# A change to a kernel

A Trainium2 kernel in Tile. Each change is traced through the code before it is run; then its result is given, and at the end why.

## The inputs

From the reference program:

~~~python
D_MODEL = 1024
BATCH = 1
SEQ = 256
DEPTH = 1
HEAD_DIM = 64
ROPE_THETA = 10000.0
NORM_EPS = 1e-6
NEG = -1e30
NSA_HEADS = 12
NSA_KV_GROUPS = 3
NSA_HPG = NSA_HEADS // NSA_KV_GROUPS
CMP_BLOCK = 32
CMP_STRIDE = 16
CMP_HIDDEN = 256
SLC_BLOCK = 64
SLC_TOPK = 16
WIN_SIZE = 512
SLC_Q_BLOCK = 64
WIN_Q_BLOCK = 128
DIL_PAIRS = ((128, 1), (512, 4), (2048, 16))
DIL_GROUPS = len(DIL_PAIRS)
DIL_HPG = 4
DIL_HEADS = DIL_GROUPS * DIL_HPG
DIL_NKEYS = max(w // d + 1 for w, d in DIL_PAIRS)
DIL_Q_BLOCK = 128
D_FF = 4 * D_MODEL
Q_A_COLS = NSA_HEADS * HEAD_DIM
KV_A_COLS = NSA_KV_GROUPS * HEAD_DIM
GATE_A_COLS = 3 * NSA_HEADS
QKV_B_COLS = DIL_HEADS * HEAD_DIM
IN_SIZES = (Q_A_COLS, KV_A_COLS, KV_A_COLS, KV_A_COLS, KV_A_COLS, KV_A_COLS, KV_A_COLS,
            GATE_A_COLS, QKV_B_COLS, QKV_B_COLS, QKV_B_COLS, D_MODEL, D_MODEL)
IN_COLS = sum(IN_SIZES)
SPLIT_POINTS = tuple(int(c) for c in np.cumsum(IN_SIZES)[:-1])
_drawn_inputs = setup_inputs
def setup_inputs(seed: int = 0) -> dict:
    key = jax.random.key(seed)
    ks = jax.random.split(key, 21)
    L = DEPTH
    def nrm(k, shape, scale):
        return scale * jax.random.normal(k, shape, jnp.float32)
    def gain(k, n):
        return 1.0 + 0.02 * jax.random.normal(k, (L, n), jnp.float32)
    return {
        "x": jax.random.normal(ks[0], (BATCH, SEQ, D_MODEL), jnp.float32),
        "norm1_g": gain(ks[1], D_MODEL),
        "w_in": nrm(ks[2], (L, D_MODEL, IN_COLS), D_MODEL ** -0.5),
        "q_norm_a": gain(ks[3], HEAD_DIM),
        "k_norm_cmp": gain(ks[4], HEAD_DIM),
        "k_norm_slc": gain(ks[5], HEAD_DIM),
        "k_norm_win": gain(ks[6], HEAD_DIM),
        "cmp_k_pos": nrm(ks[7], (L, CMP_BLOCK, HEAD_DIM), 0.2),
        "cmp_k_w1": nrm(ks[8], (L, CMP_BLOCK * HEAD_DIM, CMP_HIDDEN), (CMP_BLOCK * HEAD_DIM) ** -0.5),
        "cmp_k_w2": nrm(ks[9], (L, CMP_HIDDEN, HEAD_DIM), CMP_HIDDEN ** -0.5),
        "cmp_v_pos": nrm(ks[10], (L, CMP_BLOCK, HEAD_DIM), 0.2),
        "cmp_v_w1": nrm(ks[11], (L, CMP_BLOCK * HEAD_DIM, CMP_HIDDEN), (CMP_BLOCK * HEAD_DIM) ** -0.5),
        "cmp_v_w2": nrm(ks[12], (L, CMP_HIDDEN, HEAD_DIM), CMP_HIDDEN ** -0.5),
        "q_norm_b": gain(ks[13], HEAD_DIM),
        "k_norm_b": gain(ks[14], HEAD_DIM),
        "w_o_a": nrm(ks[15], (L, Q_A_COLS, D_MODEL), Q_A_COLS ** -0.5),
        "w_o_b": nrm(ks[16], (L, DIL_HPG * HEAD_DIM, D_MODEL), (DIL_HPG * HEAD_DIM) ** -0.5),
        "w_out": nrm(ks[17], (L, D_MODEL, D_MODEL), D_MODEL ** -0.5),
        "norm2_g": gain(ks[18], D_MODEL),
        "w_up": nrm(ks[19], (L, D_MODEL, D_FF), D_MODEL ** -0.5),
        "w_down": nrm(ks[20], (L, D_FF, D_MODEL), D_FF ** -0.5),
    }
def setup_inputs(seed=0):
    import zlib
    import numpy as np
    out = dict(_drawn_inputs(seed))
    spreads = {}
    factors = {'norm1_g': 8.0,
     'q_norm_a': 8.0,
     'k_norm_cmp': 21.825,
     'k_norm_slc': 8.0,
     'k_norm_win': 8.0,
     'cmp_k_pos': 4.916,
     'q_norm_b': 8.0,
     'k_norm_b': 8.0,
     'norm2_g': 9.471,
     'cmp_v_pos': 6.636}
    for name, (base, spread) in spreads.items():
        noise = np.random.default_rng([zlib.crc32(name.encode()), seed]).standard_normal(out[name].shape)
        drawn = base * np.exp(spread * noise) if base else spread * noise
        out[name] = __import__('jax').numpy.asarray(drawn.astype(out[name].dtype))
    for name, factor in factors.items():
        out[name] = (out[name] * factor).astype(out[name].dtype)
    return out
~~~

## The kernel

This version passes the check below.

~~~python
from contextlib import ExitStack
import concourse.bass as bass
import concourse.tile as tile
from concourse import mybir
from concourse._compat import with_exitstack
F32 = mybir.dt.float32
F32R = mybir.dt.float32r
BF16 = mybir.dt.bfloat16
AF = mybir.ActivationFunctionType
OP = mybir.AluOpType
AX = mybir.AxisListType
PSUM = bass.MemoryType.PSUM
S = 256
D_MODEL = 1024
DH = 64
EPS = 1e-6
NT = 2
NCMP = 15
CHUNKS = [("kv_c", 384), ("kv_s", 384), ("kv_w", 420), ("q_a0", 384), ("q_a1", 384),
          ("q_b0", 384), ("k_b0", 384), ("v_b0", 384), ("q_b1", 384), ("k_b1", 384), ("v_b1", 384)]
GATE_UNITS = 10
OB_AHEAD = 2
POOL_LO_END = 90
MASK_COLS = 272 + 144 + 384 + 768
D = {"qk": 1.4, "sm": 4, "pv": 1.6, "dqk": 1, "dsm": 2, "rope": 10, "turn": 0.8, "kvc": 1.5, "most": 3,
     "pool_lo": 5, "wbufs": 5, "ahead": 4, "extra": 18, "rbufs": 4, "copy": 3, "man": 0, "gpool": 0, "vpool": 1, "spool": 0, "phib": 3,
     "warm": 8, "cz": 4, "ch": 1, "ck": 4, "kneed": None}
PIECE = 840
def f(ap):
    return ap.bitcast(F32)
class Order:
    def __init__(self):
        self.clock = 0.0
        self.tasks = []
        self.events = set()
    def pe(self, us):
        self.clock += us
    def add(self, gen, delay=0.0):
        self.tasks.append([gen, self.clock + delay, None])
    def ready(self, t):
        if t[2] is not None:
            if t[2] not in self.events:
                return False
            t[2] = None
        return t[1] <= self.clock
    def step(self, t):
        r = next(t[0], self)
        if r is self:
            self.tasks.remove(t)
        elif isinstance(r, str):
            t[2] = r
        else:
            t[1] = self.clock + r
    def run_ready(self, most):
        for _ in range(most):
            t = next((t for t in self.tasks if self.ready(t)), None)
            if t is None:
                return
            self.step(t)
    def force(self):
        live = [t for t in self.tasks if t[2] is None or t[2] in self.events]
        assert live, [t[2] for t in self.tasks]
        t = min(live, key=lambda t: t[1])
        self.clock = max(self.clock, t[1])
        t[2] = None
        self.step(t)
    def pump(self, filler, most=2):
        for r in filler:
            if isinstance(r, str):
                while r not in self.events:
                    self.force()
            self.run_ready(most)
    def drain(self):
        while self.tasks:
            self.force()
@with_exitstack
def hybrid_layer(ctx: ExitStack, tc: tile.TileContext, A, out, dbg=None):
    nc = tc.nc
    const = ctx.enter_context(tc.tile_pool(name="const", bufs=1))
    raw_p = ctx.enter_context(tc.tile_pool(name="raw", bufs=D["rbufs"]))
    w_p = ctx.enter_context(tc.tile_pool(name="w", bufs=D["wbufs"]))
    big = ctx.enter_context(tc.tile_pool(name="big", bufs=1))
    tok = ctx.enter_context(tc.tile_pool(name="tok", bufs=2))
    att = ctx.enter_context(tc.tile_pool(name="att", bufs=2))
    ps = ctx.enter_context(tc.tile_pool(name="ps", bufs=2, space=PSUM))
    if D.get("man",1): ctx.enter_context(tc.manual_schedule(engines={mybir.EngineType.PE}))
    od = Order()
    pe = od.pe
    def t8(shape, dt, name):
        return big.tile(shape, dt, name=name, tag="t8", bufs=5)
    def n6(shape, dt, name):
        return big.tile(shape, dt, name=name, tag="n6", bufs=8)
    def bank(name, tag, bufs, dt=F32):
        return ps.tile([128, 512], dt, name=name, tag="bank", bufs=8)
    def acc_bank():
        return bank("acc", "acc", 2)
    def tp_bank(dt=F32):
        return bank("tp", "tp", 2, dt)
    pieces = []
    def halves(src, n):
        return [src[:, c:c + n] for c in range(0, src.shape[1], n)]
    def chunk_plan(c):
        name, n = CHUNKS[c]
        return [p for u in range(2) for p in halves(A[name][u], 2 * n)]
    def cell_plan(a, b):
        return [p for u in range(a, b) for p in halves(A["cells"][u], 768)]
    for c in range(3):
        pieces += chunk_plan(c)
    cw = [A["cw1"][:, c:min(8192, c + 768)] for c in range(0, 8192, 768)]
    for i in range(2):
        for q, p in enumerate(chunk_plan(3 + i)):
            pieces.append(p)
            pieces += [cw[n // 3] for n in range(i * 16 + q * 4, i * 16 + q * 4 + 4) if n % 3 == 0]
    pieces += cell_plan(0, GATE_UNITS)
    for c in range(5, len(CHUNKS)):
        pieces += chunk_plan(c)
    pieces += cell_plan(GATE_UNITS, 64)
    raws, parts = [], []
    taken = [0]
    def load_to(n):
        while len(raws) < min(n, len(pieces)):
            src = pieces[len(raws)]
            raw = raw_p.tile([128, PIECE], F32, name="raw", tag="raw")
            if len(raws) < 4:
                q = len(raws)
                nc.sync.dma_start(xk[:, :, q * 256:(q + 1) * 256], A["xk"][:, :, q * 256:(q + 1) * 256])
            nc.sync.dma_start(raw[:, :src.shape[1]], src)
            raws.append(raw)
    def split_to(n):
        most = min(n, len(pieces))
        while len(parts) < most:
            n = len(parts)
            load_to(n + 1)
            m = pieces[n].shape[1]
            src = raws[n][:, :m]
            if n < D["extra"] and n % 5 == 3:
                hi = att.tile([128, PIECE], F32R, name="wh", tag="P", bufs=4)
                lo = att.tile([128, PIECE], F32R, name="wl", tag="P", bufs=4)
            elif n < D["extra"] and n % 5 == 4:
                w = t8([128, 2, PIECE], F32R, "w2")
                hi, lo = w[:, 0], w[:, 1]
            else:
                hi = w_p.tile([128, PIECE], F32R, name="wh", tag="wh")
                lo = w_p.tile([128, PIECE], F32R, name="wl", tag="wl")
            nc.scalar.copy(hi[:, :m], src)
            p = D["pool_lo"]
            eng = nc.gpsimd if p and 4 <= n < POOL_LO_END and n % p == p - 1 else nc.vector
            eng.tensor_sub(lo[:, :m], src, f(hi[:, :m]))
            parts.append((hi, lo))
    def weights():
        i = taken[0]
        taken[0] += 1
        split_to(i + 1 + min(D["ahead"] + (3 if i < D["extra"] - 4 else 0), 1 + i))
        load_to(len(parts) + D["rbufs"])
        return parts[i]
    left = [0, None]
    def cell():
        if left[0] % 6 == 0:
            left[1] = weights()
        c = left[0] % 6 * 128
        left[0] += 1
        return [w[:, c:c + 128] for w in left[1]]
    ident = const.tile([128, 128], F32, name="ident")
    nc.sync.dma_start(ident, A["ident"])
    g12 = const.tile([128, 16], F32, name="g12")
    nc.sync.dma_start(g12, A["g12"])
    xk = t8([128, 2, 1024], F32, "xk")
    load_to(4)
    gr = n6([128, 2, 6, 64], F32, "gr")
    gsrc = A["gr"]
    nc.sync.dma_start(gr.rearrange("p a b c -> p (a b c)"),
                      bass.AP(tensor=gsrc.tensor, offset=gsrc.offset, ap=[[0, 128], [1, 768]]))
    rope = n6([128, NT, 2, 64], F32, "rope")
    nc.sync.dma_start(rope, A["rope"])
    ropec = const.tile([48, 2, 64], F32, name="ropec")
    nc.sync.dma_start(ropec, A["ropec"])
    posT = const.tile([128, 2, 16], F32, name="posT")
    nc.sync.dma_start(posT, A["posT"])
    cw2 = const.tile([128, 2, 2, 64], F32, name="cw2")
    nc.sync.dma_start(cw2, A["cw2"])
    rowm = const.tile([128, 1], F32, name="rowm")
    nc.sync.dma_start(rowm, A["rowm"])
    mask = const.tile([128, MASK_COLS], BF16, name="mask")
    nc.sync.dma_start(mask, A["mask"])
    identb = const.tile([128, 128], BF16, name="identb")
    nc.sync.dma_start(identb, A["identb"])
    nhalf = const.tile([128, 16], F32, name="nhalf")
    nc.gpsimd.memset(nhalf, -0.5)
    ones = const.tile([128, 128], F32, name="ones")
    nc.gpsimd.memset(ones, 1.0)
    warm = acc_bank()
    for i in range(D["warm"]):
        nc.tensor.matmul(warm[:, 0:128], ones, ones, start=True, stop=True)
    hT = [t8([128, 8, S], F32R, f"hT{i}") for i in range(2)]
    def turn_x(k):
        pt = tp_bank()
        for t in range(NT):
            nc.tensor.transpose(pt[:, t * 128:(t + 1) * 128], xk[:, t, k * 128:(k + 1) * 128], ident)
        nc.scalar.activation(hT[0][:, k], pt[:, 0:S], AF.Copy, scale=g12[:, k:k + 1])
        nc.vector.scalar_tensor_tensor(hT[1][:, k], pt[:, 0:S], g12[:, k:k + 1], f(hT[0][:, k]),
                                       op0=OP.mult, op1=OP.subtract)
    rs = const.tile([128, NT], F32, name="rs")
    idr = const.tile([128, 128], F32R, name="idr")
    ropeg = {}
    def setup():
        ss = const.tile([128, NT], F32, name="ss")
        for t in range(NT):
            junk = att.tile([128, 1024], F32, name="junk", tag="P", bufs=4)
            nc.scalar.activation(junk, xk[:, t], AF.Square, scale=1.0 / 32.0, accum_out=ss[:, t:t + 1])
        nc.vector.tensor_scalar(ss, ss, EPS, None, op0=OP.add)
        nc.gpsimd.tensor_tensor(rs, ss, nhalf[:, 0:NT], op=OP.pow)
        nc.vector.tensor_copy(idr, ident)
        for kind in (1, 2, 0, 3, 4):
            tab = const.tile([128, NT, 2, 64], F32, name=f"ropeg{kind}")
            for i in range(2):
                nc.gpsimd.tensor_mul(tab[:, :, i], rope[:, :, i],
                                     gr[:, i, kind][:, None, :].to_broadcast([128, NT, 64]))
            ropeg[kind] = tab
        tab = const.tile([48, 2, 64], F32, name="ropeg5")
        nc.gpsimd.tensor_mul(tab, ropec, gr[0:48, :, 5])
        ropeg[5] = tab
    def proj(n, post, need=None, first=False):
        acc = [acc_bank() for _ in range(NT)]
        for i in range(4):
            if first and i == 0:
                for k in range(2):
                    turn_x(k)
            hi, lo = weights()
            if first and i < 3:
                turn_x(2 * i + 2)
                turn_x(2 * i + 3)
            for t in range(NT):
                o = acc[t][:, :n]
                ts = slice(t * 128, (t + 1) * 128)
                for kk in range(2):
                    k = i * 2 + kk
                    c = slice(kk * n, (kk + 1) * n)
                    nc.tensor.matmul(o, hT[0][:, k, ts], hi[:, c], start=k == 0, stop=False)
                    nc.tensor.matmul(o, hT[0][:, k, ts], lo[:, c], start=False, stop=False)
                    nc.tensor.matmul(o, hT[1][:, k, ts], hi[:, c], start=False, stop=k == 7)
                pe(6 * n / 2400)
                if i == 3:
                    if t == 0 and need:
                        yield need
                    y = tok.tile([128, 420], F32, name="y", tag="y", bufs=3)
                    nc.scalar.activation(y[:, :n], o, AF.Copy, scale=rs[:, t:t + 1])
                    od.add(post(t, y))
                yield 0
    def normrope(y, h, kind, t, sumscale, eps):
        n = h * 64
        sq = tok.tile([128, 384], F32, name="sq", tag="sq", bufs=1)
        nc.scalar.activation(sq[:, :n], y, AF.Square, scale=sumscale)
        st = tok.tile([128, 2, 8], F32, name="st", tag="st", bufs=4)
        nc.vector.tensor_reduce(st[:, 0, :h], sq[:, :n].rearrange("p (h d) -> p h d", d=64), axis=AX.X, op=OP.add)
        nc.vector.tensor_scalar(st[:, 0, :h], st[:, 0, :h], eps, None, op0=OP.add)
        nc.gpsimd.tensor_tensor(st[:, 1, :h], st[:, 0, :h], nhalf[:, :h], op=OP.pow)
        tab = ropeg[kind]
        y4 = y.rearrange("p (h a d) -> p h a d", a=2, d=32)
        t2 = tok.tile([128, 384], F32, name="t2", tag="t2", bufs=1)
        s4 = tab[:, t, 1].rearrange("p (a d) -> p a d", a=2)
        for a in range(2):
            nc.gpsimd.tensor_mul(t2[:, :n].rearrange("p (h a d) -> p h a d", a=2, d=32)[:, :, a],
                                 y4[:, :, 1 - a], s4[:, None, a].to_broadcast([128, h, 32]))
        t1 = tok.tile([128, 384], F32, name="t1", tag="t1")
        nc.vector.tensor_mul(t1[:, :n].rearrange("p (h d) -> p h d", d=64),
                             y.rearrange("p (h d) -> p h d", d=64),
                             tab[:, t, 0][:, None, :].to_broadcast([128, h, 64]))
        nc.vector.tensor_add(t1[:, :n], t1[:, :n], t2[:, :n])
        v = t1[:, :n].rearrange("p (h d) -> p h d", d=64)
        nc.vector.tensor_mul(v, v, st[:, 1, :h][:, :, None].to_broadcast([128, h, 64]))
        return v
    copies = [0]
    def evac_copy(dst, src):
        copies[0] += 1
        if copies[0] % D["copy"]:
            nc.scalar.copy(dst, src)
        else:
            nc.vector.tensor_copy(dst, src)
    def turn(dst, src, m):
        pt = tp_bank(F32R)
        for i in range(m):
            nc.tensor.transpose(pt[:, i * 128:(i + 1) * 128], src[:, i].rearrange("p a d -> p (a d)"), idr)
        evac_copy(dst, f(pt[:, :m * 128]).rearrange("p (h c) -> p h c", c=128))
        pe(m * 0.11)
    def q_out(v, t, qd):
        ql = tok.tile([128, 6, 2, 64], F32R, name="ql", tag="qk", bufs=3)
        nc.scalar.copy(ql[:, :, 0], v)
        nc.vector.tensor_sub(ql[:, :, 1], v, f(ql[:, :, 0]))
        yield D["rope"]
        for a in range(0, 6, 3):
            turn(qd[:, a:a + 3, t * 128:(t + 1) * 128], ql[:, a:a + 3], 3)
            yield D["turn"]
    def k_out(v, h, dst):
        kd = [tok.tile([128, 6, 2, 64], F32R, name=f"kd{i}", tag="qk", bufs=3) for i in range(2)]
        vb = v[:, :, None, :].to_broadcast([128, h, 2, 64])
        nc.scalar.copy(kd[0][:, :h], vb)
        nc.vector.tensor_sub(kd[1][:, :h], vb, f(kd[0][:, :h]))
        yield D["rope"]
        for i in range(2):
            for a in range(0, h, 3):
                turn(dst(i, a), kd[i][:, a:a + 3], 3)
                yield D["turn"]
    def v_out(vt, y3):
        nc.scalar.copy(vt[:, :, 0], y3)
        (nc.gpsimd if D["vpool"] else nc.vector).tensor_sub(vt[:, :, 1], y3, f(vt[:, :, 0]))
    st_ = {}
    vC = const.tile([16, 3, 2, 64], F32R, name="vC")
    gates = const.tile([128, NT, 12, 3], F32, name="gates")
    KCOL = {(1, 0): 128, (1, 1): 0, (2, 0): 256, (2, 1): 400}
    def post_kvc(t, y):
        yield D["kvc"]
        for i in range(2):
            pt = tp_bank()
            for g in range(3):
                c = i * 192 + g * 64
                nc.tensor.transpose(pt[0:64, g * 128:(g + 1) * 128], y[:, c:c + 64], ident)
            pe(0.33)
            v = pt[0:64, 0:384].rearrange("p (g a b) -> p b g a", g=3, b=2)
            kv = st_["kvT"][i]
            nc.scalar.copy(kv[0:64, :, t * 64:(t + 1) * 64], v[:, 0])
            nc.vector.tensor_copy(kv[64:128, :, t * 64:(t + 1) * 64], v[:, 1])
            if t == 1:
                make_blk(i)
                od.events.add(f"blk{i}")
            yield 0.3
    def make_blk(i):
        b32 = att.tile([128, 16, 3, 16], F32, name="b32", tag="P", bufs=4)
        nc.gpsimd.memset(b32[:, :, :, 15], 0.0)
        src = st_["kvT"][i].rearrange("p g (c i) -> p i g c", i=8)
        for ih in range(2):
            nc.gpsimd.tensor_add(b32[:, ih * 8:(ih + 1) * 8, :, 0:15], src[:, :, :, ih:ih + 15],
                                 posT[:, i, ih * 8:(ih + 1) * 8][:, :, None, None].to_broadcast([128, 8, 3, 15]))
        bt = n6([128, 2, 16, 48], F32R, "blk")
        b3 = b32.rearrange("p i g c -> p i (g c)")
        nc.scalar.copy(bt[:, 0], b3)
        nc.vector.tensor_sub(bt[:, 1], b3, f(bt[:, 0]))
        st_[f"blk{i}"] = bt
    def cmp_mlp(i):
        yield f"blk{i}"
        blk = st_[f"blk{i}"]
        acc = bank("hacc", "pv", 1)
        o = acc[0:48, 0:256]
        for ii in range(16):
            n = i * 16 + ii
            if n % 3 == 0:
                st_["cw"] = weights()
            hi, lo = [w[:, n % 3 * 256:(n % 3 + 1) * 256] for w in st_["cw"]]
            nc.tensor.matmul(o, blk[:, 0, ii], hi, start=ii == 0, stop=False)
            nc.tensor.matmul(o, blk[:, 0, ii], lo, start=False, stop=False)
            nc.tensor.matmul(o, blk[:, 1, ii], hi, start=False, stop=ii == 15)
            pe(0.32)
            if ii % 2:
                yield 0
        z = n6([128, 256], F32, "z")[0:48]
        nc.scalar.copy(z, o)
        od.add(cmp_post(i, z))
    def cmp_post(i, z):
        a = tok.tile([48, 256], F32, name="za", tag="t1")
        nc.scalar.activation(a, z, AF.Square)
        nc.vector.tensor_scalar(a, a, 0.044715, 1.0, op0=OP.mult, op1=OP.add)
        nc.vector.tensor_mul(a, a, z)
        nc.scalar.activation(a, a, AF.Tanh, scale=0.7978845608028654)
        nc.vector.scalar_tensor_tensor(z, a, 1.0, z, op0=OP.add, op1=OP.mult)
        yield D["cz"]
        pt = tp_bank()
        for k in range(2):
            nc.tensor.transpose(pt[:, k * 48:(k + 1) * 48], z[:, k * 128:(k + 1) * 128], ident[0:48, 0:48])
        pe(0.2)
        hid = tok.tile([128, 2, 48], F32, name="hid", tag="hid", bufs=2)
        nc.scalar.activation(hid, pt[:, 0:96].rearrange("p (k c) -> p k c", k=2), AF.Copy, scale=0.5)
        yield D["ch"]
        po = tp_bank()
        if i == 0:
            for k in range(2):
                nc.tensor.matmul(po[0:48, 0:64], hid[:, k], cw2[:, 0, k], start=k == 0, stop=k == 1)
            pe(0.25)
            kc = tok.tile([48, 64], F32, name="kc", tag="hid", bufs=2)
            nc.scalar.copy(kc, po[0:48, 0:64])
            t1 = tok.tile([48, 2, 64], F32, name="kc1", tag="t1")
            st = tok.tile([48, 2], F32, name="kcs", tag="kcs", bufs=1)
            nc.scalar.activation(t1[:, 0], kc, AF.Square, scale=0.125, accum_out=st[:, 0:1])
            nc.vector.tensor_scalar(st[:, 0:1], st[:, 0:1], EPS, None, op0=OP.add)
            nc.gpsimd.tensor_tensor(st[:, 1:2], st[:, 0:1], nhalf[0:48, 0:1], op=OP.pow)
            tab = ropeg[5]
            nc.vector.tensor_mul(t1[:, 0], kc, tab[:, 0])
            for h in range(2):
                nc.vector.tensor_mul(t1[:, 1, h * 32:(h + 1) * 32], kc[:, (1 - h) * 32:(2 - h) * 32],
                                     tab[:, 1, h * 32:(h + 1) * 32])
            nc.vector.tensor_add(t1[:, 0], t1[:, 0], t1[:, 1])
            nc.vector.tensor_scalar(t1[:, 0], t1[:, 0], st[:, 1:2], None, op0=OP.mult)
            kd = [tok.tile([48, 2, 64], F32R, name=f"kcd{j}", tag=f"kcd{j}", bufs=1) for j in range(2)]
            vb = t1[:, 0][:, None, :].to_broadcast([48, 2, 64])
            nc.scalar.copy(kd[0], vb)
            nc.vector.tensor_sub(kd[1], vb, f(kd[0]))
            yield D["ck"]
            pt = tp_bank(F32R)
            for j in range(2):
                nc.tensor.transpose(pt[:, j * 48:(j + 1) * 48], kd[j].rearrange("p a d -> p (a d)"), idr[0:48, 0:48])
            pe(0.2)
            for j in range(2):
                nc.scalar.copy(st_["kT"][j][:, :, 384:400],
                               f(pt[:, j * 48:(j + 1) * 48]).rearrange("p (g c) -> p g c", g=3))
        else:
            for g in range(3):
                for k in range(2):
                    nc.tensor.matmul(po[0:16, g * 64:(g + 1) * 64], hid[:, k, g * 16:(g + 1) * 16], cw2[:, 1, k],
                                     start=k == 0, stop=k == 1)
            pe(0.7)
            y3 = po[0:16, 0:192].rearrange("p (g d) -> p g d", g=3)
            nc.scalar.copy(vC[:, :, 0], y3)
            nc.vector.tensor_sub(vC[:, :, 1], y3, f(vC[:, :, 0]))
        od.events.add(f"cmp{i}")
    def post_kv(kind):
        def run(t, y):
            v_out(st_["vSW"][:, kind - 1, t], y[:, 192:384].rearrange("p (g d) -> p g d", g=3))
            if kind == 2:
                gt = gates[:, t].rearrange("p h c -> p (h c)")
                nc.scalar.activation(gt, y[:, 384:420], AF.Exp, scale=-1.0)
                nc.vector.tensor_scalar(gt, gt, 1.0, None, op0=OP.add)
                nc.vector.reciprocal(gt, gt)
                if t == 0:
                    nc.vector.tensor_scalar(gates[:, 0, :, 0], gates[:, 0, :, 0], rowm, None, op0=OP.mult)
            v = normrope(y[:, 0:192], 3, kind, t, 0.125, EPS)
            off = KCOL[kind, t]
            yield from k_out(v, 3, lambda i, a: st_["kT"][i][:, a:a + 3, off:off + 128])
            od.events.add(f"k{kind}{t}")
        return run
    def post_q(kind, qd, name):
        def run(t, y):
            v = normrope(y[:, 0:384], 6, kind, t, 1.0, 64 * EPS)
            yield from q_out(v, t, qd(), )
            od.events.add(f"{name}{t}")
        return run
    def transpose_p(srcs, rows):
        n = len(srcs) * 128
        pt = tp_bank()
        for i, s in enumerate(srcs):
            nc.tensor.transpose(pt[0:rows, i * 128:(i + 1) * 128], s, ident)
        pe(0.11 * len(srcs))
        hi = att.tile([128, 512], F32R, name="phi", tag="phi", bufs=D["phib"])
        lo = att.tile([128, 512], F32R, name="plo", tag="plo", bufs=D["phib"])
        nc.scalar.copy(hi[0:rows, :n], pt[0:rows, :n])
        nc.vector.tensor_sub(lo[0:rows, :n], pt[0:rows, :n], f(hi[0:rows, :n]))
        return hi[0:rows, :n], lo[0:rows, :n]
    def pv(o, v, hi, lo, start, stop):
        nc.tensor.matmul(o, v[:, 0], hi, start=start, stop=False)
        nc.tensor.matmul(o, v[:, 0], lo, start=False, stop=False)
        nc.tensor.matmul(o, v[:, 1], hi, start=False, stop=stop)
        pe(hi.shape[1] * 3 / 2400)
    def store_y(o, npair, ncol, k0, c0):
        ov = o.rearrange("p (a b c) -> p b a c", b=2, c=ncol)
        y = st_["y"][:, k0:k0 + npair, c0:c0 + ncol]
        nc.scalar.copy(y[0:64], ov[:, 0])
        nc.vector.tensor_copy(y[64:128], ov[:, 1])
    def split_y(k0, k1):
        for k in range(k0, k1, 2):
            y = st_["y"][:, k:k + 2]
            nc.scalar.copy(st_["yT"][0][:, k:k + 2], y)
            nc.vector.tensor_sub(st_["yT"][1][:, k:k + 2], y, f(st_["yT"][0][:, k:k + 2]))
    def qk(o, q, ks, masks):
        for j in range(2):
            nc.tensor.matmul(o, q, ks[j], start=j == 0, stop=False)
        for n, (a, b, m) in enumerate(masks):
            nc.tensor.matmul(o[:, a:b], identb, mask[:, m:m + b - a], start=False, stop=n == len(masks) - 1)
        pe(o.shape[1] * 2.5 / 2400)
    def nsa(g, t):
        b = 2 * g + t
        if b >= 1:
            yield f"nsa_qk{b - 1}"
        if b >= 2:
            yield f"nsa{b - 2}"
        for e in (f"k1{t}", f"k2{t}", f"qa{g * 4 // 6}{t}", f"qa{(g * 4 + 3) // 6}{t}", "cmp0"):
            yield e
        PP = [att.tile([128, 2, 528], F32, name="P", tag="P", bufs=4) for _ in range(2)]
        nm = att.tile([128, 4, 3], F32, name="nm", tag="nm", bufs=2)
        den = att.tile([128, 4, 3], F32, name="den", tag="den", bufs=2)
        w = 256 if t else 128
        kT = [p[:, g] for p in st_["kT"]]
        def q(r):
            h = g * 4 + r
            return st_["qa"][h // 6][:, h % 6, t * 128:(t + 1) * 128]
        def expo(r, seg, src, dst):
            nc.scalar.activation(dst, src, AF.Exp, bias=nm[:, r, seg:seg + 1], scale=1.0,
                                 accum_out=den[:, r, seg:seg + 1])
        def negmax(dst, src, axis=AX.X):
            nc.vector.tensor_reduce(dst, src, axis=axis, op=OP.max, negate=True)
        for pair in range(2):
            P = PP[pair]
            r0 = pair * 2
            if t == 0:
                for r in (r0, r0 + 1):
                    sp = bank("sp", "s", 3)
                    qk(sp[:, 0:272], q(r), [k[:, 128:400] for k in kT], [(0, 272, 0)])
                    negmax(nm[:, r, 1:3], sp[:, 0:256].rearrange("p (s k) -> p s k", s=2))
                    negmax(nm[:, r, 0:1], sp[:, 256:272])
                    expo(r, 1, sp[:, 0:128], P[:, r % 2, 0:128])
                    expo(r, 2, sp[:, 128:256], P[:, r % 2, 128:256])
                    expo(r, 0, sp[:, 256:272], P[:, r % 2, 512:528])
                    yield D["qk"]
            else:
                sa = bank("sa", "s", 3)
                for r in (r0, r0 + 1):
                    o = sa[:, r % 2 * 256:(r % 2 + 1) * 256]
                    qk(o, q(r), [k[:, 0:256] for k in kT], [(0, 128, 0)])
                negmax(nm[:, r0:r0 + 2, 1], sa.rearrange("p (h k) -> p h k", h=2))
                for r in (r0, r0 + 1):
                    expo(r, 1, sa[:, r % 2 * 256:(r % 2 + 1) * 256], P[:, r % 2, 0:256])
                yield D["qk"]
                for r in (r0, r0 + 1):
                    sp = bank("sp", "s", 3)
                    qk(sp[:, 0:272], q(r), [k[:, 256:528] for k in kT], [(128, 272, 272)])
                    s2 = sp[:, 0:288].rearrange("p (b k) -> p b k", b=2)[:, :, 0:128]
                    negmax(nm[:, r, 2:3], s2, AX.XY)
                    negmax(nm[:, r, 0:1], sp[:, 128:144])
                    expo(r, 2, s2, P[:, r % 2, 256:512].rearrange("p (b k) -> p b k", b=2))
                    expo(r, 0, sp[:, 128:144], P[:, r % 2, 512:528])
                    yield D["qk"]
            rr = slice(r0, r0 + 2)
            nc.vector.reciprocal(den[:, rr], den[:, rr])
            nc.vector.tensor_mul(den[:, rr], den[:, rr], gates[:, t, g * 4 + r0:g * 4 + r0 + 2])
            if D["spool"]:
                nc.gpsimd.tensor_mul(P[:, :, 0:w], P[:, :, 0:w], den[:, rr, 1:2].to_broadcast([128, 2, w]))
            else:
                for r in (r0, r0 + 1):
                    nc.vector.tensor_scalar(P[:, r % 2, 0:w], P[:, r % 2, 0:w], den[:, r, 1:2], None, op0=OP.mult)
            nc.gpsimd.tensor_mul(P[:, :, w:2 * w], P[:, :, w:2 * w], den[:, rr, 2:3].to_broadcast([128, 2, w]))
            nc.gpsimd.tensor_mul(P[:, :, 512:528], P[:, :, 512:528], den[:, rr, 0:1].to_broadcast([128, 2, 16]))
        od.events.add(f"nsa_qk{b}")
        yield D["sm"]
        yield "cmp1"
        if b:
            yield f"nsa{b - 1}"
        vS, vW = st_["vSW"][:, 0], st_["vSW"][:, 1]
        segs = [(0, vS[:, 0, g], 128), (128, vW[:, 0, g], 128)]
        if t:
            segs = [(0, vS[:, 1, g], 128), (128, vS[:, 0, g], 128), (256, vW[:, 0, g], 128), (384, vW[:, 1, g], 128)]
        segs.append((512, vC[:, g], 16))
        o = None
        prev = None
        for n, (c, v, rows) in enumerate(segs):
            cur = transpose_p([PP[r // 2][:, r % 2, c:c + rows] for r in range(4)], rows)
            if prev:
                if o is None:
                    o = bank("pvo", "pv", 1)[0:64]
                pv(o, prev[1], *prev[0], n == 1, False)
            prev = (cur, v)
            yield D["pv"]
        pv(o, prev[1], *prev[0], False, True)
        store_y(o, 2, 128, 2 * g, t * 128)
        od.events.add(f"nsa{b}")
    def post_dk(half):
        def run(t, y):
            v = normrope(y[:, 0:384], 6, 4, t, 0.125, EPS)
            yield from k_out(v, 6, lambda i, a: st_[f"dk{half}"][i][:, a:a + 3, t * 128:(t + 1) * 128])
            od.events.add(f"dk{half}{t}")
        return run
    def post_dv(half):
        def run(t, y):
            v_out(st_[f"dv{half}"][:, t], y[:, 0:384].rearrange("p (h d) -> p h d", d=64))
            od.events.add(f"dv{half}{t}")
            return
            yield
        return run
    def dil(half):
        for e in [f"{n}{half}{t}" for n in ("dq", "dk", "dv") for t in range(NT)]:
            yield e
        yield "nsa5"
        if half:
            yield "dil0"
        dq, dk, dv = st_[f"dq{half}"], st_[f"dk{half}"], st_[f"dv{half}"]
        po = bank("dpo", "pv", 1)
        PS = []
        for sl in range(2):
            P = [att.tile([128, 1 + t, 384], F32, name=f"P{t}", tag="P", bufs=4) for t in range(2)]
            PS.append(P)
            for t in range(NT):
                n = t + 1
                nm = att.tile([128, 4], F32, name="dnm", tag="dnm", bufs=2)
                den = att.tile([128, 4], F32, name="dden", tag="dden", bufs=2)
                sps = []
                for kt in range(n):
                    sp = bank("dsp", "s", 3)[:, 0:384]
                    sps.append(sp)
                    for g in range(3):
                        h = sl * 3 + g
                        for j in range(2):
                            nc.tensor.matmul(sp[:, g * 128:(g + 1) * 128], dq[:, h, t * 128:(t + 1) * 128],
                                             dk[j][:, h, kt * 128:(kt + 1) * 128], start=j == 0 and g == 0, stop=False)
                    c = 416 + (t + kt) * 384
                    nc.tensor.matmul(sp, identb, mask[:, c:c + 384], start=False, stop=True)
                    pe(0.6)
                    nc.vector.tensor_reduce(nm[:, kt:kt + 1], sp, axis=AX.X, op=OP.max, negate=True)
                if t:
                    nc.vector.tensor_tensor(nm[:, 0:1], nm[:, 0:1], nm[:, 1:2], op=OP.min)
                for kt in range(n):
                    nc.scalar.activation(P[t][:, kt], sps[kt], AF.Exp, bias=nm[:, 0:1], scale=1.0,
                                         accum_out=den[:, kt:kt + 1])
                if t:
                    nc.vector.tensor_add(den[:, 0:1], den[:, 0:1], den[:, 1:2])
                nc.vector.reciprocal(den[:, 2:3], den[:, 0:1])
                nc.vector.tensor_scalar(P[t], P[t], den[:, 2:3], None, op0=OP.mult)
                yield D["dqk"]
        yield D["dsm"]
        prev = None
        for sl in range(2):
            P = PS[sl]
            for g in range(3):
                c = slice(g * 128, (g + 1) * 128)
                cur = transpose_p([P[0][:, 0, c], P[1][:, 0, c], P[1][:, 1, c]], 128)
                if prev:
                    dpv(po, dv, *prev)
                prev = (cur, sl, g)
                yield D["pv"]
        dpv(po, dv, *prev)
        store_y(po[0:64], 1, 256, 6 + half, 0)
        od.events.add(f"dil{half}")
    def dpv(po, dv, p, sl, g):
        hi, lo = p
        h = sl * 3 + g
        o = po[0:64, sl * 256:(sl + 1) * 256]
        pv(o, dv[:, 0, h], hi[:, 0:256], lo[:, 0:256], g == 0, False)
        pv(o[:, 128:256], dv[:, 1, h], hi[:, 256:384], lo[:, 256:384], False, g == 2)
    def kts(a):
        return [[p[:, k] for k in range(8)] for p in a]
    def mm3(o, a, k, start, stop):
        hi, lo = cell()
        nc.tensor.matmul(o, hi, a[0][k], start=start, stop=False)
        nc.tensor.matmul(o, hi, a[1][k], start=False, stop=False)
        nc.tensor.matmul(o, lo, a[0][k], start=False, stop=stop)
        pe(0.32)
    rb = const.tile([128, S], F32, name="rb")
    def make_rb():
        dgs = []
        for t in range(NT):
            dg = tok.tile([128, 128], F32, name="dg", tag="t2", bufs=1)
            nc.vector.tensor_scalar(dg, ident, rs[:, t:t + 1], None, op0=OP.mult)
            yield 1.5
            pb = tp_bank()
            nc.tensor.matmul(pb[:, 0:128], ones, dg, start=True, stop=True)
            pe(0.22)
            nc.scalar.copy(rb[:, t * 128:(t + 1) * 128], pb[:, 0:128])
    def gate_proj(j0, j1):
        if j0 == 0:
            st_["sg"] = [t8([128, 4, 2, S], F32, f"sg{i}") for i in range(2)]
        for j in range(j0, j1):
            acc = acc_bank()
            for k in range(8):
                mm3(acc[:, 0:S], kts(hT), k, k == 0, k == 7)
                if k in (2, 5):
                    yield 0
            v = st_["sg"][j // 8][:, j // 2 % 4, j % 2]
            if D["gpool"]:
                nc.scalar.copy(v, acc[:, 0:S])
                nc.gpsimd.tensor_mul(v, v, rb)
            else:
                nc.vector.tensor_mul(v, acc[:, 0:S], rb)
            yield 0
    def oa_proj():
        yield "nsa5"
        st_["yT"] = [t8([128, 8, S], F32R, f"yT{i}") for i in range(2)]
        split_y(0, 6)
        yield "dil0"
        st_["ma"] = [t[:, k] for t in [n6([128, 4, S], F32, f"ma{i}") for i in range(2)] for k in range(4)]
        for j in range(8):
            acc = acc_bank()
            for k in range(6):
                mm3(acc[:, 0:S], kts(st_["yT"]), k, k == 0, k == 5)
                if k == 2:
                    yield 0
            nc.scalar.copy(st_["ma"][j], acc[:, 0:S])
            yield 0
    def pump(g):
        od.pump(g, D["most"])
    kv = n6([128, 2, 3, 128], F32, "kvT")
    st_["kvT"] = [kv[:, 0], kv[:, 1]]
    def start():
        g = proj(384, post_kvc, first=True)
        yield next(g)
        setup()
        yield from g
    pump(start())
    st_["kT"] = [n6([128, 3, 528], F32R, f"kT{i}") for i in range(2)]
    st_["vSW"] = n6([128, 2, NT, 3, 2, 64], F32R, "vSW")
    pump(proj(384, post_kv(1)))
    pump(proj(420, post_kv(2)))
    od.add(make_rb())
    st_["qa"] = [n6([128, 6, S], F32R, f"qa{i}") for i in range(2)]
    st_["y"] = t8([128, 8, S], F32, "y")
    def zipped(i):
        a = proj(384, post_q(0, lambda: st_["qa"][i], f"qa{i}"))
        b = cmp_mlp(i)
        yield next(b)
        for _ in range(4):
            for g in (a, a, b, b):
                r = next(g, None)
                if r is not None:
                    yield r
        for g in (a, b):
            yield from g
    pump(zipped(0))
    for g in range(3):
        for t in range(NT):
            od.add(nsa(g, t))
    for half in range(2):
        od.add(dil(half))
    pump(zipped(1))
    def dil_proj(half):
        st_[f"dq{half}"] = n6([128, 6, S], F32R, f"dq{half}")
        pump(proj(384, post_q(3, lambda: st_[f"dq{half}"], f"dq{half}")))
        st_[f"dk{half}"] = [n6([128, 6, S], F32R, f"dk{half}{i}") for i in range(2)]
        pump(proj(384, post_dk(half), D["kneed"]))
        st_[f"dv{half}"] = n6([128, NT, 6, 2, 64], F32R, f"dv{half}")
        pump(proj(384, post_dv(half), "nsa5"))
    GJ = GATE_UNITS * 12 // 8
    pump(gate_proj(0, GJ))
    dil_proj(0)
    dil_proj(1)
    pump(gate_proj(GJ, 16))
    pump(oa_proj())
    od.drain()
    split_y(6, 8)
    sg = st_["sg"]
    for h in range(4):
        v = sg[h // 2][:, h % 2 * 2:h % 2 * 2 + 2]
        nc.scalar.activation(v, v, AF.Sigmoid)
    mcells = [t[:, k] for t in [n6([128, 6, S], F32R, f"mT{i}") for i in range(3)] for k in range(6)]
    mT = [mcells[0:16:2], mcells[1:16:2]]
    x1 = t8([128, 8, S], F32, "x1")
    nc.sync.dma_start(x1, A["xT"])
    h2 = [t8([128, 8, S], F32R, f"h2{i}") for i in range(2)]
    sq = att.tile([128, 2, S], F32, name="sqs", tag="P", bufs=4)
    def ob(j):
        acc = acc_bank()
        for k in range(2):
            mm3(acc[:, 0:S], kts(st_["yT"]), 6 + k, k == 0, k == 1)
        mm = tok.tile([128, 2, S], F32, name="mm", tag="y", bufs=3)
        nc.gpsimd.tensor_mul(mm[:, 0], st_["ma"][j], sg[j // 4][:, j % 4, 0])
        nc.vector.tensor_mul(mm[:, 1], acc[:, 0:S], sg[j // 4][:, j % 4, 1])
        nc.vector.tensor_add(mm[:, 0], mm[:, 0], mm[:, 1])
        nc.scalar.copy(mT[0][j], mm[:, 0])
        nc.vector.tensor_sub(mT[1][j], mm[:, 0], f(mT[0][j]))
    def residual(j, acc):
        nc.vector.tensor_add(x1[:, j], acc[:, 0:S], x1[:, j])
        nc.scalar.activation(h2[0][:, j], x1[:, j], AF.Copy, scale=g12[:, 8 + j:9 + j])
        nc.vector.scalar_tensor_tensor(h2[1][:, j], x1[:, j], g12[:, 8 + j:9 + j], f(h2[0][:, j]),
                                       op0=OP.mult, op1=OP.subtract)
        if j == 0:
            nc.gpsimd.tensor_mul(sq[:, 0], x1[:, j], x1[:, j])
        else:
            nc.gpsimd.tensor_mul(sq[:, 1], x1[:, j], x1[:, j])
            nc.gpsimd.tensor_add(sq[:, 0], sq[:, 0], sq[:, 1])
    for j in range(OB_AHEAD):
        ob(j)
    accs = [acc_bank() for _ in range(6)]
    for k in range(8):
        for j in range(6):
            mm3(accs[j][:, 0:S], mT, k, k == 0, k == 7)
        if k + OB_AHEAD < 8:
            ob(k + OB_AHEAD)
    for j in range(6):
        residual(j, accs[j])
    for j in (6, 7):
        acc = acc_bank()
        for k in range(8):
            mm3(acc[:, 0:S], mT, k, k == 0, k == 7)
        residual(j, acc)
    uT = [[], []]
    for i in range(10):
        n = 6 if i < 8 else 8
        ut = (n6 if i < 8 else t8)([128, n, S], F32R, f"u{i}")
        for k in range(n):
            uT[k % 2].append(ut[:, k])
    rb2 = const.tile([128, S], F32, name="rb2")
    for j in range(32):
        acc = acc_bank()
        for k in range(8):
            mm3(acc[:, 0:S], kts(h2), k, k == 0, k == 7)
        r = tok.tile([128, S], F32, name="r", tag="t1")
        nc.scalar.activation(r, acc[:, 0:S], AF.Relu)
        nc.gpsimd.tensor_mul(r, r, r)
        nc.scalar.copy(uT[0][j], r)
        nc.vector.tensor_sub(uT[1][j], r, f(uT[0][j]))
        if j == 3:
            pb = tp_bank()
            nc.tensor.matmul(pb[:, 0:S], ones, sq[:, 0], start=True, stop=True)
            nc.vector.tensor_scalar(rb2, pb[:, 0:S], 1.0 / D_MODEL, EPS, op0=OP.mult, op1=OP.add)
            nc.vector.reciprocal(rb2, rb2)
    for j in range(8):
        acc = acc_bank()
        for k in range(32):
            mm3(acc[:, 0:S], uT, k, k == 0, k == 31)
        o = tok.tile([128, S], F32, name="o", tag="y", bufs=3)
        nc.vector.tensor_mul(o, acc[:, 0:S], rb2)
        nc.vector.tensor_add(o, o, x1[:, j])
        nc.sync.dma_start(out[:, j], o)
def _constants(np):
    import ml_dtypes
    half = DH // 2
    ex = -np.arange(half, dtype=np.float32) / np.float32(half)
    inv = np.power(10000.0, ex.astype(np.float64)).astype(np.float32)
    def table(pos):
        ang = (np.asarray(pos, np.float32)[:, None] * inv[None, :]).astype(np.float64)
        c, s = np.cos(ang).astype(np.float32), np.sin(ang).astype(np.float32)
        return np.stack([np.concatenate([c, c], 1), np.concatenate([-s, s], 1)], 1)
    rope = table(np.arange(S)).reshape(NT, 128, 2, 64).transpose(1, 0, 2, 3)
    cend = np.arange(NCMP) * 16 + 31
    ropec = np.zeros((3, 16, 2, 64), np.float32)
    ropec[:, :NCMP] = table(cend)[None]
    t = np.arange(S)
    low = np.float32(-1e30)
    def m(ok):
        return np.where(ok, np.float32(0), low)
    key = np.arange(S)
    d = t[:, None] - key[None, :]
    causal = d >= 0
    ce = np.concatenate([cend, [1 << 20]])
    cm = ce[None, :] <= t[:, None]
    dil = [causal & (d <= 128), causal & (d % 4 == 0), causal & (d % 16 == 0)]
    cols = [m(causal[:128, :128]), m(causal[:128, :128]), m(cm[:128]), m(cm[128:]), m(causal[:128, :128])]
    for a, b in ((0, 0), (1, 0), (1, 1)):
        for g in range(3):
            cols.append(m(dil[g][a * 128:(a + 1) * 128, b * 128:(b + 1) * 128]))
    mask = np.concatenate(cols, 1).astype(ml_dtypes.bfloat16)
    return {
        "rope": rope, "ropec": ropec.reshape(48, 2, 64), "mask": mask,
        "ident": np.eye(128, dtype=np.float32), "identb": np.eye(128).astype(ml_dtypes.bfloat16),
        "rowm": (np.arange(128) >= 31).astype(np.float32)[:, None],
    }
def _layout(np, a):
    d = _constants(np)
    x = a["x"][0]
    d["xT"] = x.T.reshape(8, 128, S).transpose(1, 0, 2)
    d["xk"] = x.reshape(NT, 128, D_MODEL).transpose(1, 0, 2)
    d["g12"] = np.concatenate([a["norm1_g"][0].reshape(8, 128).T, a["norm2_g"][0].reshape(8, 128).T], 1)
    rows = [a[n][0] for n in ("q_norm_a", "k_norm_slc", "k_norm_win", "q_norm_b", "k_norm_b", "k_norm_cmp")]
    d["gr"] = np.concatenate(rows + [np.concatenate([r[32:], r[:32]]) for r in rows])
    w = a["w_in"][0]
    def cols(c):
        n = c.shape[1]
        return c.reshape(2, 4, 128, n).transpose(0, 2, 1, 3).reshape(2, 128, 4 * n)
    d["kv_c"] = cols(w[:, 768:1152])
    d["kv_s"] = cols(w[:, 1152:1536])
    d["kv_w"] = cols(w[:, 1536:1956])
    d["q_a0"] = cols(w[:, 0:384])
    d["q_a1"] = cols(w[:, 384:768])
    for name, c0 in (("q_b", 1956), ("k_b", 2724), ("v_b", 3492)):
        b = w[:, c0:c0 + 768].reshape(D_MODEL, 3, 4, 64).transpose(0, 2, 1, 3).reshape(D_MODEL, 768)
        d[name + "0"] = cols(b[:, :384])
        d[name + "1"] = cols(b[:, 384:])
    def cells(b):
        K, N = b.shape
        return b.reshape(K // 128, 128, N // 128, 128).transpose(2, 0, 1, 3)
    ga, gb = cells(w[:, 4260:5284]), cells(w[:, 5284:6308])
    gate = np.stack([ga, gb], 1)
    oa, ob = cells(a["w_o_a"][0]), cells(a["w_o_b"][0])
    wo = cells(a["w_out"][0])
    mix = [ob[:OB_AHEAD]]
    for k in range(8):
        mix.append(wo[:6, k])
        if k + OB_AHEAD < 8:
            mix.append(ob[k + OB_AHEAD])
    mix.append(wo[6:])
    order = [gate, oa] + mix + [cells(a["w_up"][0]), cells(a["w_down"][0])]
    blocks = np.concatenate([b.reshape(-1, 128, 128) for b in order])
    d["cells"] = blocks.reshape(64, 12, 128, 128).transpose(0, 2, 1, 3).reshape(64, 128, 1536)
    c1 = np.stack([a["cmp_k_w1"][0], a["cmp_v_w1"][0]])
    d["cw1"] = c1.reshape(32, 128, 256).transpose(1, 0, 2).reshape(128, 8192)
    c2 = np.stack([a["cmp_k_w2"][0], a["cmp_v_w2"][0]])
    d["cw2"] = c2.reshape(2, 2, 128, 64).transpose(2, 0, 1, 3)
    p = np.stack([a["cmp_k_pos"][0], a["cmp_v_pos"][0]])
    d["posT"] = p.reshape(2, 16, 128).transpose(2, 0, 1)
    return {k: np.ascontiguousarray(v) for k, v in d.items()}
def kernel(**inputs):
    import numpy as np
    import concourse.bacc as bacc
    from concourse.bass_utils import run_bass_kernel_spmd
    arrays = _layout(np, {k: np.asarray(v) for k, v in inputs.items()})
    arrays = {f"in_{k}": v for k, v in arrays.items()}
    nc = bacc.Bacc("TRN2", target_bir_lowering=False, num_devices=1)
    aps = {k[3:]: nc.dram_tensor(k, v.shape, mybir.dt.from_np(v.dtype), kind="ExternalInput").ap()
           for k, v in arrays.items()}
    out = nc.dram_tensor("out_x", (128, 8, S), F32, kind="ExternalOutput").ap()
    with tile.TileContext(nc, schedule_with_timeline_sim=True) as tc:
        hybrid_layer(tc, aps, out)
    r = run_bass_kernel_spmd(nc, [arrays], core_ids=[0])
    got = r.results[0]["out_x"]
    return np.ascontiguousarray(np.asarray(got).transpose(2, 1, 0)).reshape(1, S, D_MODEL)
~~~

## The check

Each version is built for the chip and then run in the instruction-level simulator with its race detector on. The run must end, and the outputs must be finite and agree with the reference within bounds. A version can fail by a data race, a semaphore race, a deadlock, NaN or inf, wrong values, a read of memory that it has not written, or a refusal by the build. The simulator fills memory that was never written with NaN and refuses most reads of bytes that still belong to an earlier tile. Tile gives a tile its slot at its first write; tiles of one tag take their slots in the order in which the code first writes them, while other ready work may be reordered; a deadlock over slots is found when the kernel is built.

## Change 1, to the kernel above

~~~diff
--- before.py
+++ after.py
@@ -359,15 +359,17 @@
         nc.scalar.activation(a, z, AF.Square)
         nc.vector.tensor_scalar(a, a, 0.044715, 1.0, op0=OP.mult, op1=OP.add)
         nc.vector.tensor_mul(a, a, z)
-        nc.scalar.activation(a, a, AF.Tanh, scale=0.7978845608028654)
-        nc.vector.scalar_tensor_tensor(z, a, 1.0, z, op0=OP.add, op1=OP.mult)
+        nc.scalar.activation(a, a, AF.Exp, scale=-1.5957691216057308)
+        nc.vector.tensor_scalar(a, a, 1.0, None, op0=OP.add)
+        nc.vector.reciprocal(a, a)
+        nc.vector.tensor_mul(z, z, a)
         yield D["cz"]
         pt = tp_bank()
         for k in range(2):
             nc.tensor.transpose(pt[:, k * 48:(k + 1) * 48], z[:, k * 128:(k + 1) * 128], ident[0:48, 0:48])
         pe(0.2)
         hid = tok.tile([128, 2, 48], F32, name="hid", tag="hid", bufs=2)
-        nc.scalar.activation(hid, pt[:, 0:96].rearrange("p (k c) -> p k c", k=2), AF.Copy, scale=0.5)
+        nc.scalar.copy(hid, pt[:, 0:96].rearrange("p (k c) -> p k c", k=2))
         yield D["ch"]
         po = tp_bank()
         if i == 0:
~~~

### Trace

1. The diff has three parts, all in `cmp_post`.
   - `Tanh` with scale 0.798 becomes `Exp` with scale -1.5957691216057308, in place on `a` (tag "t1", [48, 256] fp32 SBUF).
   - The fused `scalar_tensor_tensor` becomes add 1.0, `reciprocal` and `tensor_mul(z, z, a)`, touching `a` and `z` (n6, partitions 0-47).
   - The `hid` evacuation drops `scale=0.5` and becomes `nc.scalar.copy` from PSUM `pt[:, 0:96]`. No tag, bufs, bank, semaphore or DMA changes.

2. Is the algebra the same? Before: `a` = z(1 + 0.044715 z²), then z(1 + tanh(c·a)) with c = 0.79788, halved at `hid`. Since 0.5(1 + tanh u) = 1/(1 + exp(-2u)), the new factor is 1/(1 + exp(-2c·a)), and 2c = 1.5957691216. The 0.5 is absorbed, so dropping `scale=0.5` is right. The transposes only move values, so moving the factor is harmless. As mathematics it is the same GELU.

3. Are the new instructions legal?
   - `tensor_scalar(a, a, 1.0, None, op0=OP.add)` and `reciprocal(a, a)` are one-input fp32 SBUF operations on VectorE.
   - `tensor_mul(z, z, a)` has two SBUF inputs, both from partition 0, so the start quadrants agree.
   - `nc.scalar.copy(hid, pt...)` is a ScalarE read of PSUM and a write to SBUF. The 96 columns were written by the two transposes (0-47 and 48-95). It closes as legal.

4. Ordering and slots. `a` is first written by `nc.scalar.activation(a, z, AF.Square)`, as before, and last read by `tensor_mul(z, z, a)` where the fused operation read it. The chain Square, affine, mul, Exp, add, reciprocal, mul is read-after-write on tracked tiles, so each link gets a wait. `z` is rewritten before `yield D["cz"]`, and the transposes read it after. The PE program order and the `tp_bank` order are unchanged, so neither a race nor a slot cycle arises.

5. Space: no tile is added and none changes shape. Unchanged.

6. What range does the Exp see? Tanh is bounded; exp is not. The input is -1.5958·a, and fp32 exp overflows above about 88.72, so the question is whether `a` goes below -55.6. At z = -10, a = -10 - 44.7 = -54.7, exponent 87.3, still finite. At z = -10.1, a = -10.1 - 46.07 = -56.2, exponent 89.6, which overflows. The threshold is z ≈ -10.06.

7. How large is z?
   - `norm1_g` is about 1 times the factor 8.0, and reaches `hT` through `scale=g12[:, k:k + 1]`. `rs` normalises the rows of x, so the normed row has rms near 8.
   - `w_in` has scale D_MODEL^-0.5, so the kv_c columns of `y` have standard deviation near 8.
   - `cmp_k_pos` adds 0.2·4.916 = 0.98, and `cmp_v_pos` 0.2·6.636 = 1.33. The block entries then have rms near 8.1.
   - `cmp_k_w1` has scale (32·64)^-0.5 over a contraction of 2048, so z has standard deviation near 8.1 as well.
   
   The k norm comes later and does not reduce z. So z < -10.06 is about 1.24 standard deviations, near 10 per cent of 45·256 live entries, over a thousand in each of the two calls. At z = -24, a = -24 - 618 = -642 and the exponent is 1024. Overflow is certain, not marginal. The padding column c = 15 is zeroed, so there z = 0 and exp gives 1.

8. What follows the overflow? The Trainium skill's ScalarE page describes exp as overflowing far positive, and gives +Inf→+Inf for an infinite input. No clamp precedes the Exp in the code. So `a` = +inf, `a` + 1 = +inf, `reciprocal` gives 0, and z·0 = -0, a finite value that agrees with the old result, near 0. The infinity therefore heals before `hid`, and no NaN forms since z is finite. The output itself would be close to the reference.

9. Is a healed infinity accepted? The check names NaN or inf as a failure, and the outcome covers one met on the way. The passing kernel keeps every intermediate finite: masks are -1e30, not -inf, and softmax exponents are shifted by their maximum. The gates' `AF.Exp, scale=-1.0` sees inputs of standard deviation near 8, below 88. Whether the finite test applies to every instruction's result is not printed, which is the remaining doubt.

10. Weighing: legality, ordering, space and algebra close. The one fault is the unclamped `nc.scalar.activation(a, a, AF.Exp, scale=-1.5957691216057308)`, which produces inf on every schedule in the first `cmp_post`. The forecast is a failure by inf on the way; if only outputs were tested, it would pass.

Verdict before the run: it produces NaN or inf (chance of passing: 24 in 100).

### Result

The version produced NaN or inf.

~~~text
NonfiniteError: dt.float32@za_824_set:[[256, 48], [1, 256]]_acted has 1177 nonfinite elements, 9.578450520833332%
~~~

## Trying a fix

Steps 6 and 7 found it: the Exp on `a` overflows where z is below about -10.06. The message's `za_824`, written as [256, 48] by [1, 256] with function exp, is that tile; 1177 of 48·256 = 12288 is its 9.578 per cent. The Exp input needs a lower bound.

~~~diff
--- before.py
+++ after.py
@@ -360,4 +360,5 @@
         nc.vector.tensor_scalar(a, a, 0.044715, 1.0, op0=OP.mult, op1=OP.add)
         nc.vector.tensor_mul(a, a, z)
+        nc.vector.tensor_scalar(a, a, -50.0, None, op0=OP.max)
         nc.scalar.activation(a, a, AF.Exp, scale=-1.5957691216057308)
         nc.vector.tensor_scalar(a, a, 1.0, None, op0=OP.add)
~~~

With `a` at least -50, the exponent is at most 79.8 and exp about 4.5e34, finite in fp32. Its reciprocal, about 2e-35, is a normal number, so z times it stays negligible where the reference is practically zero. Large positive `a` gives exp 0 and a factor of 1. The added operation is in place on tracked `a`, with no tile or PSUM use added. The remaining risk is a changed instruction order or a second fault hidden behind the first. Chance of passing: 93 in 100.

The patched version passed the check.

The run confirms that the bound on `a` makes the version pass; the patched version was not run on a chip. It does not show how far past the limit the old exponents went. The patch cures the overflow and gives up nothing of the change, at the cost of one more VectorE instruction. The cause reads "with function exp" into the message, which prints only `_acted`; that the write is the Exp follows from the code.

## Why change 1 failed

The deciding rule comes from the message, which prints `_acted`: this check refuses a nonfinite result of a ScalarE activation inside the kernel, whatever later instructions make of it. Before the change, the bounded Tanh protected these lines, because it gives at most 1 in magnitude for any `a`. In ideal arithmetic the later reciprocal heals the infinity, but harm on a chip is unclear (not run).

The trace in hindsight. The forecast was right. Steps 6 and 7 decided it: the threshold z ≈ -10.06 and "near 10 per cent of 45·256" against 1177 of 11520 live entries, 10.2 per cent. Step 8's "`reciprocal` gives 0" rests on ideal arithmetic; nothing ran past the refusal, so that healing is not run. Step 9's doubt, whether the finite test covers results inside the kernel, is settled for this activation's result by the message, which names `za` rather than an output. Step 10's "in the first `cmp_post`" is likely, since the message does not say which call wrote the tile. The patched version's pass agrees with overflow as the one fault.

To carry over. When a bounded function such as Tanh is rewritten through an unbounded Exp, work out the largest exponent the real inputs give, scale factors included, and compare it with 88.72. A later reciprocal that would turn inf into 0 does not satisfy this check.
